# A change to a kernel

A Trainium2 kernel in raw Bass. Each change is traced through the code before it is run; then its result is given, and at the end why.

## The inputs

From the reference program:

~~~python
D_MODEL = 1024
BATCH = 1
SEQ = 512
DEPTH = 1
D_MIX = D_MODEL
D_ATTN = D_MIX // 2
D_LRU = D_MIX - D_ATTN
HEAD_DIM = 64
N_ATTN_HEADS = D_ATTN // HEAD_DIM
N_LRU_BLOCKS = 8
LRU_BLOCK = D_LRU // N_LRU_BLOCKS
CONV_WIDTH = 4
LRU_C = 8.0
Q_BLOCK = 128
N_GROUPS = 4
EXPERTS_PER_GROUP = 4
N_EXPERTS = N_GROUPS * EXPERTS_PER_GROUP
TOP_K_IN_GROUP = 2
D_EXPERT = D_MODEL // 2
LN_EPS = 1e-5
RMS_EPS = 1e-6
NEG_INF = -1e30
DEEPNORM_ALPHA = (2.0 * DEPTH) ** 0.25
DEEPNORM_BETA = (8.0 * DEPTH) ** -0.25
D_IN = 3 * D_ATTN + N_ATTN_HEADS + 2 * D_LRU
_first_inputs = first_inputs
_narrow_inputs = first_inputs
GRID_W = 64
CTX_LEN = 256
NA_HEADS = 8
NA_WIN_R = 8
NA_WIN_C = 16
GQA_HEADS = 8
GQA_KV_HEADS = 2
ROPE_THETA = 10000.0
N_EXPERTS_2 = 32
TOP_K = 4
D_FF = D_MODEL
SWIGLU_LIMIT = 7.0
SWIGLU_ALPHA = 1.702
EXPERT_BLOCK = 128
NORM_EPS = 1e-6
NA_WIDTH = NA_HEADS * HEAD_DIM
GQA_WIDTH = GQA_HEADS * HEAD_DIM
GQA_KV_WIDTH = GQA_KV_HEADS * HEAD_DIM
def setup_inputs(seed=0):
    out = dict(first_inputs(seed))
    for name, value in second_inputs(seed + 1).items():
        if name != "x":
            out[name + "_2"] = value
    return out
def setup_inputs(seed=0):
    import zlib
    import numpy as np
    out = dict(_drawn_inputs(seed))
    spreads = {}
    factors = {'ctx_2': 6.953,
     'c_ctx_2': 2.818,
     'b_mod_2': 8.0,
     'g_pre_mix_2': 8.0,
     'g_post_mix_2': 8.0,
     'g_pre_ffn_2': 8.0,
     'g_post_ffn_2': 28.038,
     'rpb_2': 51.382,
     'g_qnorm_2': 8.0,
     'g_knorm_2': 8.0,
     'b_router_2': 47.466,
     'b_gu_2': 43.319,
     'b_dn_2': 64.0}
    for name, (base, spread) in spreads.items():
        noise = np.random.default_rng([zlib.crc32(name.encode()), seed]).standard_normal(out[name].shape)
        drawn = base * np.exp(spread * noise) if base else spread * noise
        out[name] = __import__('jax').numpy.asarray(drawn.astype(out[name].dtype))
    for name, factor in factors.items():
        out[name] = (out[name] * factor).astype(out[name].dtype)
    return out
~~~

## The kernel

This version passes the check below. Parts that the changes do not touch are left out, as marked.

~~~python
from collections import namedtuple
from contextlib import ExitStack, contextmanager
import concourse.bass as bass
from concourse import mybir
F32 = mybir.dt.float32
F32R = mybir.dt.float32r
I32 = mybir.dt.int32
U32 = mybir.dt.uint32
ALU = mybir.AluOpType
ACT = mybir.ActivationFunctionType
AX = mybir.AxisListType
P = 128
# ... lines 13 to 23 left out
SLOTS = 6
HI_SLOTS = 3
AHEAD = 2
CHUNK = 2048
# ... lines 28 to 33 left out
def split3(eng, out, a, b, start, stop, seeded=False):
# ... lines 35 to 46 left out
    before = nc.snapshot_sems()
# ... lines 48 to 58 left out
def stream_sems(nc, ctx, prefix, k, used=None, after=None, offset=0, more_hi=(), slots=SLOTS, split=1):
    s = Parts()
    s.hi_made = nc.alloc_semaphore(name=f"{prefix}_hi_made")
    s.lo_made = nc.alloc_semaphore(name=f"{prefix}_lo_made")
    s.chunk_used = used if used is not None else nc.alloc_semaphore(name=(f"{prefix}_chunk_used"))
    s.after, s.offset, s.ahead, s.ahead_landed = after, offset, 0, ()
    s.raw = pieces([k.ring[:, i, :] for i in range(slots)], split)
    s.lo = pieces([k.ring_lo[:, i, :] for i in range(slots)], split)
    s.hi = pieces([k.hi_ring[:, i, :] for i in range(HI_SLOTS)] + list(more_hi), split)
    s.landed = [nc.alloc_semaphore(name=(f"{prefix}_landed{i}")) for i in range(slots * split)]
    return s
def used_by(s, c, per=0, j=0):
    return s.after[c] if s.after is not None else per * j + (c + 1 + s.offset)
def load_chunk(sp, k, s, src, c, per=0, j=0):
    slots = len(s.raw)
    if per or c >= slots:
        sp.wait_ge(s.chunk_used, used_by(s, c - slots, per, j))
    dst = s.raw[c % slots]
# ... lines 77 to 88 left out
def landed(eng, s, c, per=0, j=0):
    slots = len(s.raw)
    if per == 0 and 0 <= c < s.ahead:
# ... lines 92 to 96 left out
    eng.wait_ge(s.landed[c % slots], (per // slots) * 16 * j + 16 * (c // slots + 1))
def make_hi(act, k, s, c, per=0, j=0, whole=False):
    landed(act, s, c, per, j)
    if whole:
        act.wait_ge(s.hi_made, per * j + c)
        act.sem_inc(s.hi_made, 1)
        return
    if per or c >= len(s.hi):
        act.wait_ge(s.chunk_used, used_by(s, c - len(s.hi), per, j))
    act.activation(s.hi[c % len(s.hi)], s.raw[c % len(s.raw)], ACT.Copy).then_inc(s.hi_made, 1)
def make_lo(dve, k, s, c, per=0, j=0, whole=False):
    dve.wait_ge(s.hi_made, per * j + c + 1)
    if whole:
        dve.wait_ge(s.lo_made, per * j + c)
        dve.sem_inc(s.lo_made, 1)
        return
    dve.tensor_tensor(s.lo[c % len(s.lo)], s.raw[c % len(s.raw)], s.hi[c % len(s.hi)].bitcast(F32),
                      ALU.subtract).then_inc(s.lo_made, 1)
def chunk_halves(pe, k, s, c, width, per=0, j=0):
    pe.wait_ge(s.lo_made, per * j + c + 1)
    hi = s.hi[c % len(s.hi)].rearrange("p (a b) -> p a b", b=width)
    lo = s.lo[c % len(s.lo)].rearrange("p (a b) -> p a b", b=width)
    return hi, lo
# ... lines 120 to 145 left out
class Modulation:
# ... lines 147 to 189 left out
    def put(self, k, dve, jobs):
        for i in jobs:
            _, _, block, piece, kind, target, gain, _ = self.jobs[i]
            at = block * NBIAS + piece * KD
            bias, total = k.bias_cols[:, at:at + KD], k.small[:, 96 + KD * (i % 2):96 + KD * (i % 2) + KD]
# ... lines 195 to 198 left out
            if kind == "plain":
                dve.tensor_tensor(target, total, bias, ALU.add).then_inc(self.s.put, 1)
                continue
            ins = dve.scalar_tensor_tensor(out=target, in0=total, scalar=1.0, in1=bias, op0=ALU.add, op1=ALU.add)
# ... lines 203 to 222 left out
def first_in(nc, k, a, xn, u, chunks, whole, ada, acc, later, held):
# ... lines 224 to 226 left out
    after = [sum(o[0] <= n for o in outs) for n in range(len(chunks))]
# ... lines 228 to 239 left out
    with stage(nc) as ctx:
# ... lines 241 to 245 left out
        ss = stream_sems(nc, ctx, "in1s", k, used=s.multiplied, after=after)
# ... lines 247 to 381 left out
        def _(act):
# ... lines 383 to 394 left out
            for i in range(KD):
# ... lines 396 to 398 left out
                act.activation(whole[i % 2], k.psum[:, TURN[i], :], ACT.Identity, bias=k.mod["sh1"][:, i:i + 1],
# ... lines 400 to 416 left out
        def _(dve):
# ... lines 418 to 467 left out
            for t in range(TT):
                dve.tensor_scalar(xn[:, t, :], k.x[:, t, :], aggr[:, t, 0:1], rstd[:, t:t + 1],
                                  ALU.subtract, ALU.mult).then_inc(s.normed, 1)
# ... lines 471 to 479 left out
            make_lo(dve, k, ss, 0)
            for i in range(KD):
                dve.wait_ge(s.u_hi, i + 1)
                dve.tensor_tensor(u[1][:, i, :], whole[i % 2], u[0][:, i, :].bitcast(F32), ALU.subtract).then_inc(s.u_lo, 1)
            make_lo(dve, k, ss, 1)
            make_lo(dve, k, ss, 2)
            for n in range(len(chunks)):
                if n == DECAY_AT:
                    decay_rate()
                if n + HI_SLOTS < len(chunks):
                    make_lo(dve, k, ss, n + HI_SLOTS)
# ... lines 491 to 495 left out
def normalise(nc, k, name, src, ntt, width, dst, centre, eps, gain=None, bias=None, store=None, gate=None):
    halves = width // 512
    with stage(nc) as ctx:
# ... lines 499 to 507 left out
        def _(sp):
            if gain is not None:
                sp.dma_start(gain_t, gain.partition_broadcast(P)).then_inc(s.rows, 16)
            if bias is not None:
                sp.dma_start(bias_t, bias.partition_broadcast(P)).then_inc(s.rows, 16)
            if gate is not None:
                sp.dma_start(bias_t, gate.partition_broadcast(P)).then_inc(s.rows, 16)
            if store is not None:
# ... lines 516 to 520 left out
        def _(dve):
# ... lines 522 to 536 left out
            if gain is not None:
                dve.wait_ge(s.rows, 16 * (1 + (bias is not None) + (gate is not None)))
            out = src if gate is not None else dst
            if gate is not None:
                link(dve.tensor_tensor(gain_t, gain_t, bias_t, ALU.mult))
            if centre and gain is not None:
                for t in range(ntt):
                    ins = dve.scalar_tensor_tensor(out=dst[:, t, :], in0=src[:, t, :], scalar=aggr[:, t, 0:1],
                                                   in1=gain_t, op0=ALU.subtract, op1=ALU.mult)
                link(ins)
            dve.wait_ge(s.root, 1)
            for t in range(ntt):
                if centre and gain is not None:
                    ins = dve.scalar_tensor_tensor(out=dst[:, t, :], in0=dst[:, t, :], scalar=rstd[:, t:t + 1],
                                                   in1=bias_t, op0=ALU.mult, op1=ALU.add)
                elif centre:
                    ins = dve.tensor_scalar(dst[:, t, :], src[:, t, :], aggr[:, t, 0:1], rstd[:, t:t + 1],
                                            ALU.subtract, ALU.mult)
                elif gain is not None:
                    ins = dve.scalar_tensor_tensor(out=out[:, t, :], in0=src[:, t, :], scalar=rstd[:, t:t + 1],
                                                   in1=gain_t, op0=ALU.mult, op1=ALU.mult)
                    if bias is not None:
                        link(ins)
                        ins = dve.tensor_tensor(dst[:, t, :], dst[:, t, :], bias_t, ALU.add)
                    if gate is not None:
# ... lines 562 to 585 left out
def gates_and_lru(nc, k, a, u, z, rest, small, cumulate, xb, gb, xc, r, ig, gl, out, fixed, mod_rows, mod):
# ... lines 587 to 589 left out
    with stage(nc) as ctx:
# ... lines 591 to 658 left out
        def _(dve):
# ... lines 660 to 689 left out
            for group in range(3):
                dve.tensor_tensor(padded[:, :, 32 * group:32 * group + NH], by_tile(turned), by_tile(log),
                                  ALU.subtract).then_inc(s.logged, 1)
# ... lines 693 to 706 left out
            dve.tensor_tensor(rest, summed, fixed.parts[0:NF].bitcast(F32), ALU.subtract).then_inc(s.part_rest, 1)
            recur(3)
            dve.wait_ge(s.part_hi, 3)
            dve.tensor_tensor(fixed.parts[64:64 + NH], rest[64:64 + NH], fixed.third[64:64 + NH].bitcast(F32), ALU.subtract)
# ... lines 711 to 762 left out
        def _(act):
            def sigmoid(i):
                j, (t, b) = i // 2, ((r, "b_rg"), (ig, "b_ig"))[i % 2]
                act.wait_ge(s.gates, i + 1)
                act.activation(t[:, j, :], k.psum[:, i % 4, :], ACT.Sigmoid, bias=col(k, b, j)).then_inc(s.gated, 1)
            act.wait_ge(s.zero_x, 1)
            for j in range(NJ):
                act.activation(xc[:, j, :], xb[:, j, 3:3 + T], ACT.Identity, bias=col(k, "conv_b", j),
# ... lines 771 to 778 left out
            act.activation(z, k.psum[:, 6, :], ACT.Identity, bias=b_f).then_inc(s.biased, 1)
# ... lines 780 to 810 left out
def attend(nc, k, name, spec, probs, turned, make, first=(), ahead=()):
# ... lines 812 to 814 left out
    hi, lo = turned
# ... lines 816 to 838 left out
    with stage(nc) as ctx:
# ... lines 840 to 845 left out
        if hooks.sync is not None:
# ... lines 847 to 855 left out
        def _(pe):
# ... lines 857 to 879 left out
            def mix(pair, half):
# ... lines 881 to 892 left out
                for n in (range(middle) if half == 0 else range(middle, len(entries))):
                    v_hi, v_lo, slot, e0, e1 = entries[n]
                    dst = k.psum[:, 6 + h % 2, 256 * (pair % 2) + e0 * P:256 * (pair % 2) + e1 * P]
                    p_hi, p_lo = (x[:, pair % 2, slot, e0 * P:e1 * P] for x in (hi, lo))
# ... lines 897 to 902 left out
            for u in range(STEPS):
# ... lines 904 to 907 left out
                if mixing(u) is not None:
# ... lines 909 to 912 left out
        def _(act):
# ... lines 914 to 916 left out
            def exp(u):
# ... lines 918 to 923 left out
                act.activation(probs[u % 3][:, 0:n], logits[:, u % 2, 0:n], ACT.Exp, bias=neg_max[:, u % 2:u % 2 + 1],
                               accum_out=total[:, u % 4:u % 4 + 1]).then_inc(s.exp_done, 1)
            hooks.act(act)
            for m, group in enumerate(first):
                rounded(m, group["hi"], bank(m, group["hi"].shape[-1]))
            for u in range(STEPS):
                if 2 <= u <= NU + 1:
# ... lines 931 to 933 left out
                    for i, (g0, g1) in enumerate(parts(v)):
                        m = at["p", v, i]
                        dst = hi[:, (v // 2) % 2, g0:g1, (v % 2) * P:(v % 2 + 1) * P]
# ... lines 937 to 939 left out
                for i, group in enumerate(spec.late.get(u, ())):
                    if group["after"]:
                        act.wait_ge(s.scored, group["after"])
                    rounded(at["l", u, i], group["hi"], bank(at["l", u, i], group["hi"].shape[-1]))
                hooks.act_step(act, u, s)
                if leaving(u) is not None:
# ... lines 946 to 950 left out
        def _(dve):
            def rest(m, dst, src, half):
                dve.wait_ge(s.rounded, m + 1)
                dve.tensor_tensor(dst, src, half.bitcast(F32), ALU.subtract).then_inc(s.split, 1)
            def find_max(u):
                h, t = u // TILES, u % TILES
                dve.wait_ge(s.scored, u + 1)
                if spec.bias is not None:
                    part, bias = spec.bias(logits[:, u % 2, :], h, t)
                    dve.tensor_tensor(part, part, bias, ALU.add).then_inc(s.biased, 1)
# ... lines 961 to 975 left out
            for m, group in enumerate(first):
                rows = group["rows"]
                rest(m, group["lo"], k.psum[rows, 4 + m % 2, 0:group["lo"].shape[-1]], group["hi"][rows])
            for u in range(STEPS):
# ... lines 980 to 984 left out
                if 2 <= u <= NU + 1:
                    v = u - 2
                    for i, (g0, g1) in enumerate(parts(v)):
                        m = at["p", v, i]
                        dst, half = (x[:, (v // 2) % 2, g0:g1, (v % 2) * P:(v % 2 + 1) * P] for x in (lo, hi))
                        rest(m, dst, bank(m, (g1 - g0) * P).rearrange("p (g n) -> p g n", n=P), half)
                for i, group in enumerate(spec.late.get(u, ())):
                    m, rows = at["l", u, i], group["rows"]
                    rest(m, group["lo"], k.psum[rows, 4 + m % 2, 0:group["lo"].shape[-1]], group["hi"][rows])
                hooks.dve_step(dve, u, s)
                if spec.splits and leaving(u - 1) is not None:
# ... lines 996 to 998 left out
                    dve.tensor_tensor(out_lo, k.psum[rows, 6 + h % 2, :], out_hi.bitcast(F32), ALU.subtract).then_inc(s.out_lo, 1)
def forgetting_attention(nc, k, a, q, kf, v, o, fixed, mod_rows, bias_rows, following, raw):
# ... lines 1001 to 1008 left out
    spec.splits, spec.bias, spec.late = False, None, {}
# ... lines 1010 to 1024 left out
    def make(nc, ctx):
# ... lines 1026 to 1032 left out
        def sync(sp):
# ... lines 1034 to 1039 left out
            for c in range(4):
                sp.dma_start(raw[c].rearrange("p (a b) -> p a b", a=2), following[c]).then_inc(s.w_landed, 16)
# ... lines 1042 to 1087 left out
        def q_lo(eng, h):
            eng.wait_ge(s.q_hi, h + 1)
            dst, src = halves(h, 1)
            eng.tensor_tensor(dst, src, halves(h, 0)[0].bitcast(F32), ALU.subtract).then_inc(s.q_lo, 1)
        def key_hi(act, j):
            act.activation(k_hi[:, j, :], kf[:, j, :], ACT.Copy).then_inc(s.k_hi, 1)
        def key_lo(eng, j):
            eng.wait_ge(s.k_hi, j + 1)
            eng.tensor_tensor(k_lo[:, j, :], kf[:, j, :], k_hi[:, j, :].bitcast(F32), ALU.subtract).then_inc(s.k_lo, 1)
        def value_hi(act, i):
            act.activation(v_hi[:, 2 * i:2 * i + 2, :], v[:, 2 * i:2 * i + 2, :], ACT.Copy).then_inc(s.v_hi, 1)
        def value_lo(eng, i):
            eng.wait_ge(s.v_hi, i + 1)
            eng.tensor_tensor(v_lo[:, 2 * i:2 * i + 2, :], v[:, 2 * i:2 * i + 2, :],
                              v_hi[:, 2 * i:2 * i + 2, :].bitcast(F32), ALU.subtract).then_inc(s.v_lo, 1)
# ... lines 1103 to 1132 left out
def block_one_mixer(nc, k, a):
# ... lines 1134 to 1147 left out
    def area(first, n, cols, dtype=F32):
        t = (k.arena if dtype is F32 else k.arena_r)[:, first:first + n * cols]
# ... lines 1150 to 1186 left out
    raw, lower = ([t[:, c:c + CHUNK] for c in (4096, 6144, 10240, 0)] for t in (k.arena, k.arena_r))
    forgetting_attention(nc, k, a, q, kf, v, o, fixed, mod_rows, bias_rows, following, raw)
# ... lines 1189 to 1201 left out
    project_and_normalise(nc, k, "out1", branches, mixed, (upper, lower, raw), area(8192, 2, D), 4, 4, None,
# ... lines 1203 to 1215 left out
def project_and_normalise(nc, k, name, first, mixed, weights, tmp, upper, lower, last, rows, routers, xn, u):
    W = sum(ws.shape[1] for ws, _ in routers)
    router, bias = router_weights(k, W), router_bias(k, W)
# ... lines 1219 to 1223 left out
    hi, lo, raw = weights
    two = lambda t: x_rows(k.psum[:, 2 * (t % 2):2 * (t % 2) + 2, :])
    x_rows = lambda ap: ap.rearrange("p a n -> p (a n)")
    with stage(nc) as ctx:
# ... lines 1228 to 1232 left out
        def _(sp):
            if first:
                sp.dma_start(k.pair[0:4 * KD, 0, 0:P], first.columns[1]).then_inc(s.columns, 16)
            if last is not None:
                sp.dma_start(raw[3].rearrange("p (a b) -> p a b", a=last.shape[1]), last).then_inc(s.last, 16)
# ... lines 1238 to 1240 left out
            for ws, bs in routers:
# ... lines 1242 to 1244 left out
                sp.dma_start(bias[:, c:c + n], bs.partition_broadcast(P)).then_inc(s.router, 16)
# ... lines 1246 to 1252 left out
        def _(pe):
            def multiply_branches(t):
                if t >= 1:
                    pe.wait_ge(s.part, t)
                for kk in range(KD):
# ... lines 1258 to 1267 left out
                    for half in range(2):
                        w = [x[c][:, j * D + 512 * half:j * D + 512 * half + 512] for x in (hi, lo)]
# ... lines 1270 to 1282 left out
            def multiply(t):
# ... lines 1284 to 1288 left out
                for kk in range(KD):
# ... lines 1290 to 1293 left out
                    for half in range(2):
                        b = [x[c][:, j * D + 512 * half:j * D + 512 * half + 512] for x in (hi, lo)]
# ... lines 1296 to 1322 left out
        def _(act):
# ... lines 1324 to 1338 left out
            def spread(t, meant, minus, out, total, done):
                act.wait_ge(meant, t + 1)
                act.activation(out, k.x[:, t, :], ACT.Square, bias=minus[:, t:t + 1],
# ... lines 1342 to 1358 left out
            if first:
                for kk in range(KD):
                    if kk % 2 == 0:
                        act.activation(hi[kk // 2], raw[kk // 2], ACT.Copy).then_inc(s.w_hi, 1)
# ... lines 1363 to 1370 left out
            for c in range(upper, 4):
                if c == 3 and last is not None:
                    act.wait_ge(s.last, 16)
                act.activation(hi[c], raw[c], ACT.Copy).then_inc(s.w_hi, 1)
# ... lines 1375 to 1413 left out
        def _(dve):
# ... lines 1415 to 1481 left out
            if first:
                for kk in range(KD):
                    if kk % 2 == 0:
                        c = kk // 2
                        dve.wait_ge(s.w_hi, c + 1)
                        dve.tensor_tensor(lo[c], raw[c], hi[c].bitcast(F32), ALU.subtract).then_inc(s.w_lo, 1)
                    dve.wait_ge(s.m_hi, kk + 1)
                    dve.scalar_tensor_tensor(out=mixed[1][kk], in0=first.whole[kk], scalar=first.gain[kk],
                                             in1=mixed[0][kk].bitcast(F32), op0=ALU.mult, op1=ALU.subtract).then_inc(s.m_lo, 1)
# ... lines 1491 to 1499 left out
            for c in range(lower, 4):
                if c >= upper:
                    dve.wait_ge(s.w_hi, c - upper + 1)
                dve.tensor_tensor(lo[c], raw[c], hi[c].bitcast(F32), ALU.subtract).then_inc(s.w_lo, 1)
# ... lines 1504 to 1515 left out
def route(nc, k, name, experts, top, groups, m):
    E, G = experts, groups
    W = E + G
# ... lines 1519 to 1524 left out
    biased = m.bias is not None
    columns = 2 * NI if biased else NI
    with stage(nc) as ctx:
# ... lines 1528 to 1543 left out
        bias, logits = router_bias(k, W), take(TT, W)
# ... lines 1545 to 1560 left out
        def _(sp):
            if con is not None:
                sp.dma_start(con.rows, con.src).then_inc(s.con_landed, 16)
            if biased:
                b_up, b_down = m.bias
# ... lines 1566 to 1575 left out
            raw = pieces([k.ring[:, i, :] for i in range(SLOTS)], m.split)
            for c, src in enumerate(first_chunks(m, e)):
                sp.dma_start(raw[c].rearrange("p (a b) -> p a b", a=src.shape[1]), src).then_inc(R.ahead_landed[c], 16)
# ... lines 1579 to 1598 left out
        def _(pe):
# ... lines 1600 to 1605 left out
            if con is not None:
# ... lines 1607 to 1619 left out
        def _(act):
# ... lines 1621 to 1623 left out
            if con is not None:
# ... lines 1625 to 1630 left out
            if con is not None:
# ... lines 1632 to 1638 left out
                for kk in range(KD):
                    act.activation(con.turned[:, kk, :], k.psum[:, CONTEXT_BANKS[kk // 2], kk % 2 * CTX:kk % 2 * CTX + CTX],
                                   ACT.Identity, bias=k.mod["shc"][:, kk:kk + 1], scale=k.mod["scc"][:, kk:kk + 1])
        @block.vector
        def _(dve):
# ... lines 1644 to 1655 left out
            link(dve.tensor_tensor(logits, psum, wide(bias, 1, TT), ALU.add))
            dve.sem_inc(s.logits, 1)
            if G:
                glog = logits[:, :, 0:G]
                first_max(glog, G, g_best, g_cand, g_hot)
                dve.tensor_tensor(g_shift, glog, wide(g_best, 2, G), ALU.subtract).then_inc(s.gexp_in, 1)
# ... lines 1662 to 1683 left out
            dve.sem_inc(s.chosen, 1)
            dve.tensor_tensor(shifted, best, wide(best[:, :, 0], 2, top), ALU.subtract).then_inc(s.wexp_in, 1)
# ... lines 1686 to 1691 left out
            dve.sem_inc(s.weighed, 1)
            if con is not None:
# ... lines 1694 to 1703 left out
            link(dve.tensor_tensor(start, upto, blocks, ALU.subtract))
# ... lines 1705 to 1709 left out
            dve.sem_inc(s.items, 1)
            rank = k.psum[:, 1, 0:TT * E].rearrange("p (t e) -> p t e", t=TT)
            link(dve.tensor_tensor(pos, rank, wide(start, 1, TT), ALU.add))
            link(dve.tensor_scalar(upto[:, E - 1:E], upto[:, E - 1:E], 1.0, None, ALU.subtract))
# ... lines 1714 to 1721 left out
            dve.sem_inc(s.placed, 1)
# ... lines 1723 to 1752 left out
def up_chunks(m, e, part):
    w, first = part
    rows = w[bass.ds(e, 1)].rearrange(m.row_view, p=P)
    per = CHUNK // m.split // m.width
    return [rows[:, i * per:(i + 1) * per, first:first + m.width] for i in range(KD // per)]
# ... lines 1758 to 1761 left out
def bias_wide(k):
    return k.arena[:, BIAS_AT:BIAS_AT + 2 * D]
Experts = namedtuple("Experts", "width experts top gate up down row_view bias down_bias swiglu whole x y context split")
def experts(nc, k, name, m, ending):
    R = k.route
    FK = m.width // P
    SPLIT = m.split
    KPC, KPD = CHUNK // SPLIT // m.width, CHUNK // SPLIT // D
    BANKS = m.width // 512
    nA = nC = KD // KPC
# ... lines 1772 to 1777 stand in the diff
    def take(n, rounded=False, rows=P):
        at[0] += n
        return (k.arena_r if rounded else k.arena)[0:rows, at[0] - n:at[0]]
    def tiles(n, rounded=False):
        return take(n * P, rounded).rearrange("p (k n) -> p k n", k=n)
    xg = take(D)
    xw = [tiles(KD) for _ in range(2)] if WHOLE else None
    x_hi, x_lo = [tiles(KD, True) for _ in range(2)], [tiles(KD, True) for _ in range(2)]
    h = take(m.width)
    gate, sig, prod = (take(m.width) for _ in range(3))
# ... lines 1788 to 1793 left out
        first_y = [prod, h, take(D), take(D)]
    more_hi = [take(CHUNK, True) for _ in range(SLOTS - HI_SLOTS)]
    assert at[0] <= (BIAS_AT if biased else ARENA)
    FIRST = SLOTS * SPLIT
    UP, YB, TB = 0, 4, 6
    def after(n):
        return SPLIT * (n + 1) - 1
    def up_banks(half):
        return k.psum[:, UP + BANKS * half:UP + BANKS * (half + 1), :].rearrange("p b n -> p (b n)")
    def turned_banks(tile, n):
        return tile.rearrange("p k n -> p (k n)"), k.psum[:, TB:TB + n // 4, :].rearrange("p b n -> p (b n)")
# ... lines 1805 to 1811 stand in the diff
        block = ctx.enter_context(nc.Block())
        PAIRS = (R.max_items - 1) // 2
        @block.sync
        def _(sp):
            def up(e, part, c0, per, j):
                for i, src in enumerate(up_chunks(m, e, part)):
                    if per or c0 + i >= ss.ahead:
                        load_chunk(sp, k, ss, src, c0 + i, per, j)
            def down(e, c0, per, j):
                for q in range(nB):
                    src = m.down[bass.ds(e, 1), q * P * KPD:(q + 1) * P * KPD, :]
                    load_chunk(sp, k, ss, src.rearrange("a (k p) n -> p (a k) n", p=P), c0 + q, per, j)
# ... lines 1824 to 1828 left out
            up(e, m.up, nA, 0, 0)
            if biased:
                for i, t in enumerate((3, 0, 1, 2)):
                    sp.wait_ge(s.y_made, i + 1)
                    sp.dma_start(m.y[t * P:(t + 1) * P, :], first_y[t]).then_inc(R.y_ready, 16)
            with sp.Fori(0, PAIRS) as i:
                for p in (1, 2):
                    j = 2 * i + p
                    with sp.If(j < n):
                        if biased:
                            sp.wait_ge(s.bias_wide, 2 * j - 1)
                            sp.dma_start(bias_row(k, (p + 1) % 2), m.bias[0][bass.ds(expert(j + 1), 1)]
                                         ).then_inc(R.row_landed[(p + 1) % 2], 16)
                        e = expert(j)
                        up(e, m.gate, -nB, PER, j)
                        down(expert(j - 1), nA - nB, PER, j)
                        up(e, m.up, nA, PER, j)
            down(expert(n - 1), -nB, PER, n)
            if biased:
                sp.wait_ge(s.bias_wide, 2 * n)
            then.sync(sp, PER * n)
        @block.gpsimd
        def _(pool):
            n = pool.value_load(R.last[0:1, 0:1], min_val=0, max_val=R.max_items - 1) + 1
            def gather(j, first=False):
# ... lines 1854 to 1859 left out
                pool.sem_inc(s.settled, 1)
                pool.indirect_dma_start(xg, None, m.x, bass.IndirectOffsetOnAxis(ap=idx.bitcast(U32), axis=0),
                                        bounds_check=T - 1, oob_is_err=False).then_inc(s.gathered, 16)
            def scatter(j):
# ... lines 1864 to 1867 left out
                pool.sem_inc(s.settled, 1)
# ... lines 1869 to 1874 left out
            def widen(half, j, parity, count):
                pool.wait_ge(R.row_landed[parity], 16 * count)
                pool.wait_ge(s.seeded, 2 * j - 1 + half)
                pool.sem_inc(s.settled, 1)
# ... lines 1879 to 1881 left out
            pool.sem_inc(s.y_put, 1)
# ... lines 1883 to 1885 left out
            if biased:
                pool.wait_ge(s.gathered, 32)
                widen(0, 1, 1, 1)
                widen(1, 1, 1, 1)
                pool.wait_ge(R.y_ready, 16 * TT)
            with pool.Fori(0, PAIRS) as i:
                for p in (1, 2):
                    j = 2 * i + p
                    with pool.If(j < n):
                        gather(j + 1)
                        if biased:
# ... lines 1897 to 1902 stand in the diff
            pool.sem_inc(s.finished, 1)
        @block.tensor
        def _(pe):
            n = pe.value_load(R.last[0:1, 0:1], min_val=0, max_val=R.max_items - 1) + 1
            def turn_x(j, first=False):
                pe.wait_ge(s.gathered, 16 * j + 16)
                if not first:
                    pe.wait_ge(s.h_lo, j - 1)
                    pe.wait_ge(s.x_lo, j)
                for kk in range(KD):
                    ins = pe.transpose(k.psum[:, TB + kk // 4, (kk % 4) * P:(kk % 4 + 1) * P],
                                       xg[:, kk * P:(kk + 1) * P], k.ident[:])
                ins.then_inc(s.x_turned, 1)
            def turn_h(j):
                pe.wait_ge(s.h_part, j + 1)
                pe.wait_ge(s.x_lo, j + 2)
                for kk in range(FK):
                    ins = pe.transpose(k.psum[:, TB + kk // 4, (kk % 4) * P:(kk % 4 + 1) * P],
                                       h[:, kk * P:(kk + 1) * P], k.ident[:])
                ins.then_inc(s.h_turned, 1)
            def up(p, half, c0, per, j, before=None):
                for i in range(KD // KPC):
# ... lines 1925 to 1930 stand in the diff
                    for kk in range(KPC):
                        kd = KPC * i + kk
                        for b in range(BANKS):
                            out = k.psum[:, UP + BANKS * half + b, :]
                            cols = slice(512 * b, 512 * b + 512)
                            if c in WHOLE:
                                raw = ss.raw[c % SLOTS].rearrange("p (a b) -> p a b", b=m.width)[:, kk, cols]
                                ins = pe.matmul(out, xw[p][:, kd, :], raw, start=kd == 0 and not biased, stop=kd == KD - 1)
                                continue
                            ins = split3(pe, out, (x_hi[p][:, kd, :], x_lo[p][:, kd, :]), [x[:, kk, cols] for x in w],
                                         kd == 0 and not biased, kd == KD - 1, biased)
                    ins.then_inc(ss.chunk_used, 1)
            def down(j, c0, per, jj):
                pe.wait_ge(s.h_lo, jj)
                for q in range(nB):
                    w = chunk_halves(pe, k, ss, c0 + q, D, per, jj)
# ... lines 1947 to 1955 left out
            if biased:
                for t in range(TT):
                    ins = pe.transpose(k.psum[0:m.experts, YB, t * P:(t + 1) * P], k.comb[:, t, :], k.ident[:])
                ins.then_inc(s.comb_turned, 1)
                pe.wait_ge(s.comb_read, TT)
# ... lines 1961 to 1966 left out
                ins.then_inc(s.y_summed, 1)
            if biased:
                pe.wait_ge(s.y_made, 1)
            turn_x(0, True)
            if biased:
                pe.wait_ge(s.y_made, TT)
# ... lines 1973 to 1979 left out
            up(0, 1, nA, 0, 0)
            with pe.Fori(0, PAIRS) as i:
                for p in (1, 2):
                    j = 2 * i + p
                    with pe.If(j < n):
                        pe.wait_ge(s.x_lo, j + 1)
                        pe.wait_ge(s.part_read, 2 * j - 1)
                        up(p % 2, 0, -nB, PER, j, before=lambda: turn_h(j - 1))
                        down(j - 1, nA - nB, PER, j)
                        turn_x(j + 1)
                        pe.wait_ge(s.part_read, 2 * j)
                        up(p % 2, 1, nA, PER, j)
            turn_h(n - 1)
            down(n - 1, -nB, PER, n)
            then.tensor(pe)
        @block.scalar
        def _(act):
            n = act.value_load(R.last[0:1, 0:1], min_val=0, max_val=R.max_items - 1) + 1
            def read_x(j, p, free=True):
# ... lines 1999 to 2003 left out
                if WHOLE:
# ... lines 2005 to 2020 left out
            def seed(half, j):
                act.wait_ge(s.bias_wide, 2 * j - 1 + half)
                act.wait_ge(s.part_read, 2 * j - 1 + half)
                act.activation(up_banks(half), seeds[half], ACT.Copy).then_inc(s.seeded, 1)
# ... lines 2025 to 2028 left out
            if biased:
                act.wait_ge(s.comb_turned, 1)
                for t in range(TT):
                    act.activation(comb_t[32 * t:32 * t + m.experts], k.psum[0:m.experts, YB, t * P:(t + 1) * P],
                                   ACT.Copy).then_inc(s.comb_read, 1)
            make_hi(act, k, ss, 0)
            if biased:
                act.wait_ge(s.y_summed, 1)
                for t in (3, 0, 1, 2):
                    act.activation(first_y[t], k.psum[:, 2 * t:2 * t + 2, :].rearrange("p b n -> p (b n)"),
                                   ACT.Copy).then_inc(s.y_made, 1)
            make_hi(act, k, ss, 1)
            read_x(0, 0, False)
            for c in range(nA + nC):
                if c >= 2:
                    make_hi(act, k, ss, c, whole=c in WHOLE)
                if c == nA - 1:
                    read_x(1, 1)
                if c == nA + after(1):
                    if not m.swiglu:
                        act.wait_ge(ss.chunk_used, FIRST + nA)
# ... lines 2050 to 2052 left out
            with act.Fori(0, PAIRS) as i:
                for p in (1, 2):
                    j = 2 * i + p
                    with act.If(j < n):
                        for l in range(PER):
                            c = l - nB
                            make_hi(act, k, ss, c, PER, j, c in WHOLE)
# ... lines 2060 to 2063 left out
                            if l == nA + after(2):
                                if not m.swiglu:
                                    act.wait_ge(ss.chunk_used, PER * j + (FIRST - nB + nA))
# ... lines 2067 to 2069 left out
                        act.wait_ge(ss.chunk_used, PER * j + (FIRST + nA))
                        put_y(j - 1)
                        read_x(j + 1, (p + 1) % 2)
            make = [make_hi(act, k, ss, -nB + q, PER, n) for q in range(min(nB, HI_SLOTS * SPLIT))]
            read_h(n - 1)
            for q in range(len(make), nB):
                make_hi(act, k, ss, -nB + q, PER, n)
            act.wait_ge(ss.chunk_used, PER * n + FIRST)
# ... lines 2078 to 2080 left out
        def _(dve):
            n = dve.value_load(R.last[0:1, 0:1], min_val=0, max_val=R.max_items - 1) + 1
            def lo_x(j, p):
                dve.wait_ge(s.x_hi, j + 1)
                if WHOLE:
                    dve.wait_ge(s.x_whole, j + 1)
                part, banks = turned_banks(x_lo[p], KD)
                dve.tensor_tensor(part, banks, turned_banks(x_hi[p], KD)[0].bitcast(F32), ALU.subtract).then_inc(s.x_lo, 1)
            def lo_h(j):
                dve.wait_ge(s.h_hi, j + 1)
                part, banks = turned_banks(h_lo, FK)
                dve.tensor_tensor(part, banks, turned_banks(h_hi, FK)[0].bitcast(F32), ALU.subtract).then_inc(s.h_lo, 1)
# ... lines 2093 to 2108 left out
            def silu_up(j, used):
# ... lines 2110 to 2113 left out
                dve.sem_inc(s.h_part, 1)
            dve.sem_inc(ss.chunk_used, FIRST)
            if biased:
                for half in range(2):
                    dve.wait_ge(s.y_made, half + 2)
                    dve.tensor_copy(up_banks(half), seeds[half]).then_inc(s.seeded, 1)
            make_lo(dve, k, ss, 0)
            lo_x(0, 0)
            for c in range(nA + nC):
                if c >= 1:
                    make_lo(dve, k, ss, c, whole=c in WHOLE)
                if c == nA - 1:
                    lo_x(1, 1)
                if c == nA + after(0):
                    if m.swiglu:
                        clip_gate(0, nA)
                if c == nA + after(1):
                    if m.swiglu:
                        glu_gate(0)
                    else:
                        silu_gate(0)
            if biased:
                dve.wait_ge(R.y_ready, 16 * TT)
            with dve.Fori(0, PAIRS) as i:
                for p in (1, 2):
                    j = 2 * i + p
# ... lines 2140 to 2146 stand in the diff
                                else:
                                    silu_up(j - 1, PER * j - nB)
                            if l == HT_BEFORE + after(1):
                                lo_h(j - 1)
                            if l == nA + after(1) and m.swiglu:
                                clip_gate(j, PER * j - nB + nA)
                            if l == nA + after(2):
                                if m.swiglu:
                                    glu_gate(j)
                                else:
                                    silu_gate(j)
                        lo_x(j + 1, (p + 1) % 2)
            if m.swiglu:
                glu_up(n - 1, PER * n - nB)
            else:
                silu_up(n - 1, PER * n - nB)
            make_lo(dve, k, ss, -nB, PER, n)
            lo_h(n - 1)
            for q in range(1, nB):
                make_lo(dve, k, ss, -nB + q, PER, n)
            then.vector(dve)
def combine_and_normalise(nc, k, a, y, gate_dram, xn, ahead, con, finished, chunk_used, offset):
    R = k.route
    got = k.arena[:, 4096:4096 + 2 * TT * D].rearrange("p (m d) -> p m d", d=D)
    gate, gain, bias = k.rows[:, 0, :], k.rows[:, 1, :], k.pair.rearrange("p a n -> p (a n)")
# ... lines 2172 to 2198 left out
    def sync(sp, chunks):
# ... lines 2200 to 2204 left out
        sp.dma_start(bias, a["ln2_b"][0].partition_broadcast(P)).then_inc(s.affine, 16)
        sp.wait_ge(chunk_used, chunks + offset)
        for i, (src, _) in enumerate(con.chunks):
            if i == 2:
                sp.wait_ge(finished, 1)
# ... lines 2210 to 2217 left out
    def scalar(act):
# ... lines 2219 to 2232 left out
        def spread(t):
            act.wait_ge(s.meant, t + 1)
            act.activation(got[:, 2 * t, :], k.x[:, t, :], ACT.Square, bias=minus[:, t:t + 1],
# ... lines 2236 to 2268 left out
    def vector(dve):
# ... lines 2270 to 2282 left out
        def affine(t):
# ... lines 2284 to 2291 left out
            dve.scalar_tensor_tensor(out=x, in0=x, scalar=rstd[:, t:t + 1], in1=bias, op0=ALU.mult,
# ... lines 2293 to 2312 left out
def combine_and_store(nc, k, y, gain_dram, gate_dram, out, finished, *rest):
# ... lines 2314 to 2321 left out
    def sync(sp, chunks):
        sp.dma_start(gain, gain_dram.partition_broadcast(P)).then_inc(s.rows, 16)
        sp.dma_start(gate, gate_dram.partition_broadcast(P)).then_inc(s.rows, 16)
        sp.wait_ge(finished, 1)
# ... lines 2326 to 2397 left out
def block_one_moe(nc, k, a):
    k.route.max_items = 23
    m = Experts(width=512, experts=16, top=2, gate=(a["w_e_gate"][0], 0), up=(a["w_e_up"][0], 0), down=a["w_e_down"][0],
                row_view="a (k p) n -> p (a k) n", bias=None, down_bias=None, swiglu=False, whole=(),
# ... lines 2402 to 2475 left out
def second_in(nc, k, a, xn, u, chunks, qb, kb, tables, ahead):
# ... lines 2477 to 2482 left out
    after = [sum(o[0] <= n for o in outs) for n in range(len(chunks))]
# ... lines 2484 to 2494 left out
    with stage(nc) as ctx:
# ... lines 2496 to 2498 left out
        ss = stream_sems(nc, ctx, "in2", k, used=s.multiplied, after=after, slots=4)
        ss.ahead = ahead
# ... lines 2501 to 2558 left out
        def _(act):
            def put_x(i):
# ... lines 2561 to 2564 left out
                act.activation(out, psum, ACT.Identity, bias=k.mod["sh1_2"][:, i:i + 1],
# ... lines 2566 to 2574 left out
            for n in range(len(chunks)):
# ... lines 2576 to 2581 left out
                for m, (chunk, use, i) in enumerate(outs):
# ... lines 2583 to 2586 left out
                    if at is not None and at >= 4:
                        act.wait_ge(stored[at % 4], 16 * (at // 4))
                    use["put"](act, link, k.psum[:, m % 4, :], i).then_inc(s.emptied, 1)
                    if at is not None:
# ... lines 2591 to 2597 left out
        def _(dve):
# ... lines 2599 to 2613 left out
            def rotate(src, heads, t):
# ... lines 2615 to 2623 left out
                dve.tensor_tensor(v[:, :, :, 0], p1, p2, ALU.subtract)
                link(dve.tensor_tensor(v[:, :, :, 1], p3, p4, ALU.add))
            make_lo(dve, k, ss, 0)
            for i in range(KD):
                dve.wait_ge(s.u_hi, i + 1)
                dve.tensor_tensor(u[1][:, i, :], whole[:, i % 2, :], u[0][:, i, :].bitcast(F32), ALU.subtract).then_inc(s.u_lo, 1)
            make_lo(dve, k, ss, 1)
            make_lo(dve, k, ss, 2)
            for n in range(len(chunks)):
                if n + HI_SLOTS < len(chunks):
                    make_lo(dve, k, ss, n + HI_SLOTS)
# ... lines 2635 to 2649 left out
                if n == K_ROTATE:
                    for t in range(TT):
                        rotate(kb, 2, t)
                    dve.sem_inc(s.rotated, 1)
# ... lines 2654 to 2661 left out
def neighbour_attention(nc, k, a, qa, ka, va, oat):
# ... lines 2663 to 2687 left out
    def bias(logits, h, t):
# ... lines 2689 to 2702 left out
    spec.products, spec.bias, spec.mix, spec.out = products, bias, mix, out
    def make(nc, ctx):
# ... lines 2705 to 2731 left out
        def q_lo(eng, h):
            eng.wait_ge(s.q_hi, h + 1)
            dst, src = halves(h, 1)
            eng.tensor_tensor(dst, src, halves(h, 0)[0].bitcast(F32), ALU.subtract).then_inc(s.q_lo, 1)
        def key_hi(act, j):
            act.activation(k_hi[:, j, :], ka[:, j, :], ACT.Copy).then_inc(s.k_hi, 1)
        def key_lo(eng, j):
            eng.wait_ge(s.k_hi, j + 1)
            eng.tensor_tensor(k_lo[:, j, :], ka[:, j, :], k_hi[:, j, :].bitcast(F32), ALU.subtract).then_inc(s.k_lo, 1)
        def value_hi(act, i):
            act.activation(v_hi[:, 2 * i:2 * i + 2, :], va[:, 2 * i:2 * i + 2, :], ACT.Copy).then_inc(s.v_hi, 1)
        def value_lo(eng, i):
            eng.wait_ge(s.v_hi, i + 1)
            eng.tensor_tensor(v_lo[:, 2 * i:2 * i + 2, :], va[:, 2 * i:2 * i + 2, :],
                              v_hi[:, 2 * i:2 * i + 2, :].bitcast(F32), ALU.subtract).then_inc(s.v_lo, 1)
# ... lines 2747 to 2778 left out
def grouped_attention(nc, k, a, qr, kr, kvb, obt):
# ... lines 2780 to 2789 left out
    spec.bias = None
    def asked(h):
        dst, rows = queries[:, h % 2, :], slice(HD, P)
        return dict(src=[qr[:, t, h].rearrange("p w d -> p (w d)") for t in range(TT)], hi=dst, lo=dst[rows], rows=rows,
# ... lines 2794 to 2807 left out
    def keys(g):
        made = []
        for b0, b1 in ((0, 4), (4, 6)):
            cols = slice(b0 * P, b1 * P)
            made.append(dict(src=[kr[:, b, g].rearrange("p w d -> p (w d)") for b in range(b0, b1)],
                             hi=k_hi[:, g, cols], lo=k_lo[:, g, cols], rows=slice(0, P), by=4 * TT * g, after=0))
# ... lines 2814 to 2818 left out
    def make(nc, ctx):
# ... lines 2820 to 2824 left out
        def pool(pool):
            for w in range(2):
                pool.wait_ge(s.v_hi, w + 1)
                pool.tensor_tensor(v_lo[:, :, :, w], v, v_hi[:, :, :, w].bitcast(F32), ALU.subtract).then_inc(s.v_lo, 1)
# ... lines 2829 to 2837 left out
def merge(nc, k, branches, gate_b, fourth, zt, following):
    gates = (k.ring[:, 4:6, :].rearrange("p a (k n) -> p (a k) n", n=T), gate_b)
    hi = [k.hi_ring[:, i, :] for i in range(HI_SLOTS)] + [fourth]
    raw, lo = [k.ring[:, i, :] for i in range(4)], [k.ring_lo[:, i, :] for i in range(4)]
    with stage(nc) as ctx:
# ... lines 2843 to 2846 left out
        def _(sp):
            sp.dma_start(gate_b, k.branch_gates[1].rearrange("(k p) n -> p k n", p=P)).then_inc(s.gate_b, 16)
            for c in range(3):
                sp.wait_ge(s.multiplied, 4 * c + 4)
                sp.dma_start(raw[c].rearrange("p (a b) -> p a b", a=2), following[c]).then_inc(next_landed[c], 16)
            sp.wait_ge(next_landed[2], 16)
        @block.tensor
        def _(pe):
            for c in range(4):
                pe.wait_ge(s.w_lo, c + 1)
                w = [x[c].rearrange("p (k n) -> p k n", n=512) for x in (hi, lo)]
# ... lines 2858 to 2866 left out
        def _(act):
# ... lines 2868 to 2871 left out
            def next_hi(c):
                act.wait_ge(s.multiplied, 4 * c + 4)
                act.wait_ge(next_landed[c], 16)
                act.activation(hi[c], raw[c], ACT.Copy).then_inc(s.next_hi, 1)
            for c in range(4):
                act.activation(hi[c], raw[c], ACT.Copy).then_inc(s.w_hi, 1)
# ... lines 2878 to 2886 left out
        def _(dve):
            def lower(c):
                dve.wait_ge(s.w_hi, c + 1)
                dve.tensor_tensor(lo[c], raw[c], hi[c].bitcast(F32), ALU.subtract).then_inc(s.w_lo, 1)
            def next_lower(c):
                dve.wait_ge(s.next_hi, c + 1)
                dve.tensor_tensor(lo[c], raw[c], hi[c].bitcast(F32), ALU.subtract)
# ... lines 2894 to 2900 left out
            def z_lo(f):
# ... lines 2902 to 2904 left out
                dve.tensor_tensor(out, whole, half.bitcast(F32), ALU.subtract)
# ... lines 2906 to 2928 left out
def block_two_mixer(nc, k, a):
    def area(first, n, cols, dtype=F32):
        t = (k.arena if dtype is F32 else k.arena_r)[:, first:first + n * cols]
# ... lines 2932 to 2990 left out
def block_two_moe(nc, k, a, out):
    k.route.max_items = 47
    w_gu = a["w_gu_2"][0]
    m = Experts(width=1024, experts=32, top=4, gate=(w_gu, 0), up=(w_gu, 1024), down=a["w_dn_2"][0],
                row_view="a (k p) n -> p (a k) n", bias=[a["b_gu_2"][0], a["b_dn_2"][0]], down_bias=2048, swiglu=True,
# ... lines 2996 to 3010 left out
        k.ident, k.ones, k.before, k.causal = (sb(n, [P, P]) for n in ("ident", "ones", "before", "causal"))
# ... lines 3012 to 3065 left out
~~~

## The check

Each version is built for the chip and then run in the instruction-level simulator with its race detector on. The run must end, and the outputs must be finite and agree with the reference within bounds. A version can fail by a data race, a semaphore race, a deadlock, NaN or inf, wrong values, a read of memory that it has not written, or a refusal by the build. The simulator fills memory that was never written with NaN and refuses most reads of bytes that still belong to an earlier tile. The race detector takes semaphore waits and drains, with what follows from them, as order. Queue order serves between TensorE's matmuls and transposes, except in the row-tile case below; on another engine it does not order a compute instruction's write after an earlier compute instruction's read, whatever the distance. It also counts as data races, when nothing orders them, two engines on one PSUM bank and 32-partition quadrant, reads included; two matmuls from different row tiles of one tiling mode into one bank and quadrant; and two Pool instructions in which different Q7 cores both read or both write the same 16 partitions, the cores being counted from each operand's start partition. A wait on an engine's compute instruction covers its earlier compute instructions. Most reads of SBUF or PSUM bytes last written under another tensor's name are refused, padding included.

## Change 1, to the kernel above

~~~diff
--- before.py
+++ after.py
@@ -1772,6 +1772,7 @@
     nB = FK // KPD
     PER = nA + nB + nC
     WHOLE = m.whole
+    POOL_LO = nB + nA + 2 if m.bias is not None else PER
     HT_BEFORE = SPLIT * max(1, nA // SPLIT - 2)
     biased = m.bias is not None
     at = [0]
@@ -1805,7 +1806,7 @@
     with stage(nc) as ctx:
         s = sems(nc, ctx, name, "idx", "to_row", "settled", "gathered", "x_turned", "x_whole", "x_hi", "x_lo", "part_read",
                  "scaled", "line_done", "sig", "h_part", "h_turned", "h_hi", "h_lo", "y_put", "y_stored", "bias_wide",
-                 "seeded", "comb_turned", "comb_read", "y_summed", "y_made", "finished")
+                 "seeded", "pool_lo", "comb_turned", "comb_read", "y_summed", "y_made", "finished")
         ss = stream_sems(nc, ctx, name, k, offset=FIRST, more_hi=more_hi, split=SPLIT)
         ss.ahead, ss.ahead_landed = chunks_ahead(m), R.ahead_landed
         then = ending(nc, s.finished, ss.chunk_used, FIRST)
@@ -1897,6 +1898,10 @@
                             pool.wait_ge(s.gathered, 16 * j + 32)
                             widen(0, j + 1, (p + 1) % 2, i + 2)
                             widen(1, j + 1, (p + 1) % 2, i + 2)
+                            c = POOL_LO - nB
+                            pool.wait_ge(ss.hi_made, PER * j + c + 1)
+                            pool.tensor_tensor(ss.lo[c % len(ss.lo)], ss.raw[c % len(ss.raw)],
+                                               ss.hi[c % len(ss.hi)].bitcast(F32), ALU.subtract).then_inc(s.pool_lo, 1)
                         scatter(j - 1)
             scatter(n - 1)
             pool.wait_ge(s.y_stored, 16 * n + 16)
@@ -1925,6 +1930,8 @@
                     c = c0 + i
                     if before is not None and i == HT_BEFORE:
                         before()
+                    if per and c == POOL_LO - nB:
+                        pe.wait_ge(s.pool_lo, j)
                     w = chunk_halves(pe, k, ss, c, m.width, per, j)
                     if i == 0 and biased:
                         pe.wait_ge(s.seeded, 2 * j + half + 1)
@@ -2140,7 +2147,7 @@
                     with dve.If(j < n):
                         for l in range(PER):
                             c = l - nB
-                            make_lo(dve, k, ss, c, PER, j, c in WHOLE)
+                            make_lo(dve, k, ss, c, PER, j, c in WHOLE or l == POOL_LO)
                             if l == after(1):
                                 if m.swiglu:
                                     glu_up(j - 1, PER * j - nB)
~~~

### Trace

1. Hunks in order.
 - `POOL_LO = nB + nA + 2` when biased, else `PER`.
 - One more semaphore, `pool_lo`, in `sems(...)`.
 - Pool, under `if biased` in the pair loop: a wait on `ss.hi_made`, then `tensor_tensor` raw − hi into `ss.lo[c % len(ss.lo)]`, incrementing `pool_lo`.
 - PE `up`: `pe.wait_ge(s.pool_lo, j)` before `chunk_halves` when `per and c == POOL_LO - nB`.
 - DVE: the `make_lo` call takes the `whole` branch at `l == POOL_LO`.

2. Numbers. The second experts stage has width 1024. Its `split` is left out. `ss.raw[c % SLOTS]` fits split 1, which gives KPC = KPD = 2, nA = nB = nC = 4, PER = 12, FIRST = 6. Then POOL_LO = 10 and c = 6. `lo`, `raw` and `hi` (3 + 3 `more_hi`) have 6 entries each, so c = 6 uses slot 0. With split 2, c = 10 of 12 slots has the same structure: an up chunk, third in its half. The unbiased stage has POOL_LO = PER: `range(PER)` never reaches it, and PE's c stops at nA + nC − 1, below PER − nB. That stage is unchanged.

3. Does each side pick the same trips? PE calls `up(..., -nB, PER, j)` with c = −4..−1, then c = 4..7, so c = 6 occurs once per j. The prologue has per = 0, so no Pool wait there; DVE's prologue `make_lo(..., whole=c in WHOLE)` still writes the data. The tail uses c = −4..−1 only. Pool increments once per j from j = 1 under the same `j < n`: after j = 1 the value is 1, after j = 7 it is 7, after j = n − 1 it is n − 1. PE waits for j. The counts match.

4. Are raw and hi ready when Pool reads? Pool waits `hi_made >= 12j + 7`. ACT counts chunks 0..7 in the prologue, so chunk c of trip j is increment 12j + c + 1: at j = 1, c = 6 it is 19. ACT passed `landed` before that activation, which orders the DMA into raw as well. The bytes are written under the same views as DVE used.

5. Is `lo[0]` free when Pool writes it? Its previous contents are chunk c = 0, written by DVE and read by `down`. ACT's `make_hi` for c = 6 waits `used_by(s, 0)` = 12j + 7, counting the initial FIRST = 6. That is PE's completion of chunk 0, and PE had waited `lo_made` from DVE. The path DVE → PE → ACT → Pool orders both the old write and the old read.

6. Can anyone overwrite slot 0 while Pool works? The next user is c = 0 of trip j + 1. SP and ACT both wait for chunk 6's `chunk_used`; DVE follows through `hi_made`. PE increments that after waiting `pool_lo >= j`, so Pool's reads and write are finished. At the last trip slot 0 is not reused by the tail's c = −4..−1 (slots 2..5), and PE's wait still covers Pool's access for later users.

7. Could `lo_made` let PE in early, or race? At l = 10 DVE waits `hi_made >= 12j + 7` and `lo_made >= 12j + 6`, then increments. The wait on its own preceding count keeps the immediate increment behind chunk 5's engine completion; chunk 7's increment follows. `lo_made` no longer proves the data for chunk 6, but PE's `pool_lo` wait stands before `chunk_halves` and the matmuls.

8. Is there a cycle through Pool's queue? Before the new op Pool needs `gathered` 16j + 32 and `seeded` 2j + 1 and 2j + 2. PE already needs that gather for `turn_x(j + 1)` and `seeded` 2j + 2 at c = 4, both ahead of c = 6. `seed(1, j)` waits `bias_wide` 2j, from Pool's previous trip, and `part_read` 2j, from trip j − 1's banks. Pool's previous scatter already preceded `gather(j + 1)`. Beyond `landed`, ACT's `make_hi` for c = 6 itself needs only chunk 0 used. `put_y(j - 1)`, for which the scatter seems to wait, follows ACT's whole l loop; the new op precedes that scatter. No wait points forward. The scatter's and ACT's inner lines are left out.

9. Is the operation legal on Pool? All operands are SBUF rings; none is PSUM, which the Trainium skill forbids to this engine. `grouped_attention` has the same form of `pool.tensor_tensor` with a bitcast hi. Operands cover whole partitions from 0, so each core takes its own 16 at read and write. `widen`'s body is left out, but its known target is the wide bias at `BIAS_AT`, apart from ring slot 0, so stale bytes between cores do not arise from the printed lines.

10. Would `6 in WHOLE` break it? `whole=` is left out. Then ACT skips writing hi, yet `landed` still follows SP's wait on chunk 0, so Pool's write stays ordered, and PE uses raw. Harmless.

11. Weighing: no fault found. The riskiest access is Pool's write of `lo[0]` before PE's split matmuls, closed by `pe.wait_ge(s.pool_lo, j)`. The forecast is a pass, with the left-out Pool and ACT lines as the remaining doubt.

Verdict before the run: it passes the check (chance of passing: 88 in 100).

### Result

The version passed the check. It also gave the right result on a Trainium2 chip.

## Why change 1 passed

A near version failed with a semaphore race:

~~~text
SemaphoreRace: DVE (I-13846) increments semaphore 153:e2_lo_made from 34 to 35 and is not ordered after PE (I-12706)'s wait for it >= 29, which can be met by DVE (I-13821) (incremented it to 29) and also by this update: on hardware the wait may pass after either.
~~~

From that version to this one:

~~~diff
--- before.py
+++ after.py
@@ -2148,8 +2148,5 @@
                         for l in range(PER):
                             c = l - nB
-                            if l == POOL_LO:
-                                dve.sem_inc(ss.lo_made, 1)
-                            else:
-                                make_lo(dve, k, ss, c, PER, j, c in WHOLE)
+                            make_lo(dve, k, ss, c, PER, j, c in WHOLE or l == POOL_LO)
                             if l == after(1):
                                 if m.swiglu:
~~~

The easiest place to break was DVE's handover of the chunk that Pool now lowers. DVE must still count that chunk in `lo_made`, because every later `pe.wait_ge(s.lo_made, per * j + c + 1)` relies on the total.

The near version used a bare `dve.sem_inc(ss.lo_made, 1)`. Its message says the update from 34 to 35 could also meet PE's wait for 29, which DVE's I-13821 was meant to meet. The Trainium skill's page "PSUM — Partial Sum Buffer" gives the mechanism: a sequencer instruction's increment can fire once earlier engine work is dispatched, not completed.

This version passes `c in WHOLE or l == POOL_LO`, so `make_lo` takes its `whole` branch. That waits on `hi_made` and then `dve.wait_ge(s.lo_made, per * j + c)`. The count is already 34 before the step to 35, so the increment cannot stand in for an earlier one.

The number 35 fixes the shape: `PER * j + c + 1` reaches it with split 2, where PER is 24, POOL_LO 18, c 10 and j 1. Pool's data has its own order: `pe.wait_ge(s.pool_lo, j)` stands before `chunk_halves`. Slot 10 is free because ACT waited for chunk −2's use before raising `hi_made` to 24j + 11.

The trace in hindsight. The forecast was right. Step 7 decided it, naming the wait on DVE's own preceding count; that chunk is 9, not "chunk 5's".

Steps 2 to 11 used split 1, a guess since `split` is left out; 12j + 7 never equals 35.
- Step 3: "c = 4..7" is 8..15, and the tail is −8..−1.
- Step 4: "12j + 7" is 24j + 11, 35 at j = 1; the prologue covers 0..15.
- Step 5: "chunk c = 0, read by `down`" is chunk −2, read by the gate `up`.
- Step 6: the next user is c = −2 of trip j + 1, not c = 0. "At the last trip slot 0 is not reused" fails: slot 10 is reused by the tail's −2, guarded by `used_by`.
- Step 8: "needs only chunk 0 used" is chunk −2, and "c = 4" ahead of "c = 6" is 8 ahead of 10.
- Steps 9 and 11: slot 0 is slot 10.
- Step 10: the question is `10 in WHOLE`, and "Harmless" does not hold there: PE would read `ss.raw[c % SLOTS]`, entry 4, while the chunk was loaded into entry 10. The kernel before the change passes, so chunk 10 is not in `WHOLE`.

Steps 8 and 9 rested on left-out lines; the result settles those doubts for this run.

To carry over. When one engine's chunk moves to another but it still bumps a shared counting semaphore, check that the bare increment is ordered after each wait that does not count it or after the increments which that wait counts, as a wait for its own preceding count does here, and that the consumer waits on the new producer's semaphore.
